# A change to a kernel

A Trainium2 kernel in raw Bass. Each change is traced through the code before it is run; then its result is given, and at the end why.

## The inputs

From the reference program:

~~~python
D_MODEL = 1024
BATCH = 1
SEQ = 256
DEPTH = 2
CHUNK = 64
N_MEM = 256
EPS = 1e-6
MASK_VALUE = -1e30
D_MIX = D_MODEL
HG_HEADS = 4
HG_DIM = D_MIX // 4 // HG_HEADS
D_A = HG_HEADS * HG_DIM
D_B = D_MIX // 4
CONV_W = 3
CONV_GROUPS = 4
D_C = D_MIX - D_A - D_B
MLA_HEADS = 8
MLA_V = D_C // MLA_HEADS
MLA_NOPE = 64
MLA_ROPE = 32
Q_LORA = D_MODEL // 4
KV_LORA = D_MODEL // 8
ROPE_THETA = 10000.0
Q_BLOCK = 128
SPLIT_SIZES = (D_A, D_A, D_A, D_A, D_B, D_B, D_B, Q_LORA, KV_LORA, MLA_ROPE)
D_IN = 4 * D_A + 3 * D_B + Q_LORA + KV_LORA + MLA_ROPE
XA_HEADS = 4
XA_DIM = D_MODEL // XA_HEADS
N_GROUPS = 4
EXPERTS_PER_GROUP = 8
N_EXPERTS = N_GROUPS * EXPERTS_PER_GROUP
TOP_K = 2
D_EXPERT = D_MODEL // 4
kernel_name = 'hybrid_chunk_causal_block'
~~~

The reference program's inputs, by name, type and shape:

~~~text
x: float32 [1, 256, 1024]
mem: float32 [1, 256, 1024]
positions: int32 [1, 256]
norm_mix: float32 [2, 1024]
w_in: float32 [2, 1024, 2208]
hgrn_lower_bounds: float32 [2, 256]
hgrn_norm: float32 [2, 64]
conv_w: float32 [2, 3, 256]
conv_norm: float32 [2, 256]
mla_q_norm: float32 [2, 256]
mla_w_uq: float32 [2, 256, 768]
mla_kv_norm: float32 [2, 128]
mla_w_ukv: float32 [2, 128, 1024]
mla_out_norm: float32 [2, 512]
w_out: float32 [2, 1024, 1024]
norm_cross: float32 [2, 1024]
norm_mem: float32 [2, 1024]
xa_wq: float32 [2, 1024, 1024]
xa_wk: float32 [2, 1024, 1024]
xa_wv: float32 [2, 1024, 1024]
xa_wo: float32 [2, 1024, 1024]
norm_ffn: float32 [2, 1024]
router_group_w: float32 [2, 1024, 4]
router_group_b: float32 [2, 4]
router_expert_w: float32 [2, 4, 1024, 8]
router_expert_b: float32 [2, 4, 8]
expert_w_gate: float32 [2, 32, 1024, 256]
expert_w_up: float32 [2, 32, 1024, 256]
expert_w_down: float32 [2, 32, 256, 1024]
final_norm: float32 [1024]
~~~

## The kernel

This version passes the check below. Parts that the changes do not touch are left out, as marked.

~~~python
from contextlib import ExitStack
import numpy as np
import concourse.bass as bass
from concourse import mybir
F32 = mybir.dt.float32
I32 = mybir.dt.int32
U8 = mybir.dt.uint8
U32 = mybir.dt.uint32
ALU = mybir.AluOpType
ACT = mybir.ActivationFunctionType
AX = mybir.AxisListType
P = 128
L = 2
S = 256
D = 1024
T = S // P
# ... lines 17 to 22 left out
MH, NOPE, ROPE, MV = 8, 64, 32, 64
# ... lines 24 to 26 left out
XH, XD = 4, 256
NG, EG = 4, 8
NE = NG * EG
# ... lines 30 to 32 left out
QUAD = 4
RING = 6
UNIT = 4096
LEVELS = 4
WARM_UP = 10
LEAST_BLOCK = 8
UNIT_DMAS = 1
LOADED = 16 * UNIT_DMAS
# ... lines 41 to 56 left out
def unit_width(n):
    name, w, n0, n1, rows = UNITS[n]
    chunks = {"uq": 2, "ukv": 1}.get(name, KC)
    return chunks * (n1 - n0)
UNIT_AT = [0]
for _n in range(len(UNITS)):
    UNIT_AT.append(UNIT_AT[-1] + P * unit_width(_n))
QUADS_PER_STEP = 1
UNITS_PER_QUAD = 6
STEP_UNITS = QUADS_PER_STEP * UNITS_PER_QUAD
DRAIN = 6
EARLY = 6
EARLY_QUAD = 1
EARLY_ORDER = ((2, 0, 1, 3, 4), (0, 1, 5, 3, 2, 4))
assert STEP_UNITS % RING == 0
MOE_STEPS = NE // QUAD // QUADS_PER_STEP
EXPERT_UNITS = NE // QUAD * UNITS_PER_QUAD
PARTED = [EXPERT_UNITS - 3, EXPERT_UNITS - 2, EXPERT_UNITS - 1]
QUADS = MOE_STEPS * QUADS_PER_STEP
# ... lines 76 to 89 left out
    for at, unit in enumerate(units_in_use_order(lay)):
# ... lines 91 to 109 left out
    return next(n for n, use in enumerate(EARLY_USES) if use[:2] == (lay, k))
# ... lines 111 to 132 left out
    before = RING_ORDER[n - RING][1] if RING <= n < len(RING_ORDER) else None
    return HALVED_BEHIND.index(before) if before in HALVED_BEHIND else None
# ... lines 135 to 150 left out
def shape_tables():
# ... lines 152 to 165 left out
    half = ROPE // 2
# ... lines 167 to 210 left out
def hybrid_trunk(nc, tables, level_masks, a, out):
    with ExitStack() as ctx:
        def sb(name, shape, dt=F32, stack=ctx):
            return stack.enter_context(nc.sbuf_tensor(name, shape, dt))
        def sem(name):
            return ctx.enter_context(nc.semaphore(name))
# ... lines 217 to 225 left out
        result = early[5][:, 0:T * D].rearrange("p (t d) -> p t d", t=T)
# ... lines 227 to 233 left out
        def pm(lay, name):
            x, w = PARAMS[name]
            return ptab[:, lay, x:x + w]
# ... lines 237 to 243 stand in the diff
        nt = sb("nt", [P, 2])
        minus_half = sb("minus_half", [P, 2])
        mem_rs = sb("mem_rs", [P, 2])
# ... lines 247 to 259 left out
        with ExitStack() as st:
# ... lines 261 to 268 left out
            gate = sb("gate", [P, 2, S], F32, st)
            small = sb("small", [P, 64], F32, st)
            with ExitStack() as s1:
# ... lines 272 to 277 left out
                ql = sb("ql", [P, 2, S], F32, s1)
# ... lines 279 to 305 left out
            later_place = sb("later_place", [P, T, NE], F32, st)
        behind_mixer = TABLES["blk64"][0]
        last_gain = [ropeT.rearrange("p a s -> p (a s)"), tab[:, behind_mixer:behind_mixer + D // 2]]
# ... lines 309 to 316 stand in the diff
                  "r_exp": 2, "r_exp_e": 2, "r_chosen": 2, "ffn_rstd": 2, "first_slots": 1,
                  "half_done": 2, "half_kept": 3}
        M = {n: sem(n) for n in counts}
        def in_layer(lay, name, n):
            return lay * counts[name] + n
        pe_job, act_emptied, dve_emptied = sem("pe_job"), sem("act_emptied"), sem("dve_emptied")
        of_experts = ["rounds", "sel_written", "comb_written", "m_gather", "m_up", "m_turn", "m_down", "m_scatter",
                      "xt_ready", "silu", "hid_ready", "turned", "ya_ready", "yv_ready"]
        EXPERTS = [{n: sem(f"{n}{lay}") for n in of_experts} for lay in range(L)]
        LATER_ROUNDS = [{n: sem(f"later_{n}{lay}") for n in [n for n in of_experts if n not in ("rounds", "m_scatter")] + ["places_moved"]} for lay in range(L)]
# ... lines 327 to 330 left out
        early_in = [sem(f"early_in{n}") for n in range(EARLY)]
        unit_free = sem("unit_free")
        early_free = sem("early_free")
        half_free = sem("half_free")
# ... lines 335 to 340 stand in the diff
        xT_in = sem("xT_in")
        tables_in = sem("tables_in")
# ... lines 343 to 362 left out
        first_scaled = sem("first_scaled")
        second_scaled = sem("second_scaled")
        stored = sem("stored")
# ... lines 366 to 369 left out
        def _(sp):
# ... lines 371 to 375 left out
            def load_early(lay, n):
                behind = len(EARLY_ORDER[lay]) - EARLY_ORDER[lay].index(n)
                dst, src = expert_unit(lay, (EARLY_QUAD + 1) * UNITS_PER_QUAD - behind, early[n])
                sp.dma_start(dst, src).then_inc(early_in[n], 16)
            def load_quarter_early(lay, n, quarter):
                behind = len(EARLY_ORDER[lay]) - EARLY_ORDER[lay].index(n)
                dst, src = expert_unit(lay, (EARLY_QUAD + 1) * UNITS_PER_QUAD - behind, early[n])
                x = slice(quarter * UNIT // 4, (quarter + 1) * UNIT // 4)
                sp.dma_start(dst[:, x], src[:, x]).then_inc(early_in[n], 16)
            def static_unit(base, n):
# ... lines 386 to 388 left out
                if before == "in_b" and of == 0:
                    k = UNIT_NUMBER[NEXT_AHEAD]
                    src = fixed_units[1:2, UNIT_AT[k]:UNIT_AT[k + 1]].rearrange("l (p x) -> p (l x)", p=P)
# ... lines 392 to 402 left out
                if before == 0:
                    load_quarter_early(of, 4, 3)
                    sp.wait_ge(M["normed"], in_layer(of, "normed", 6))
                    sp.wait_ge(h_moved, 2 * T * (of + 1))
                    load_quarter_early(of, 4, 1)
                if halved(n) is not None:
                    sp.wait_ge(half_free, len(HALVED_BEHIND) * of + halved(n) + 1)
                    dst, src = expert_unit(lay, name, ring[slot])
                    sp.dma_start(dst[:, 0:UNIT // 2], src[:, 0:UNIT // 2]).then_inc(half_in[halved(n)], 16)
                    sp.wait_ge(unit_free, base + (n + 1))
                    sp.dma_start(dst[:, UNIT // 2:UNIT], src[:, UNIT // 2:UNIT]).then_inc(unit_in[slot], 16)
# ... lines 414 to 422 left out
                if isinstance(name, int):
                    dst, src = expert_unit(lay, name, ring[slot])
                else:
                    k = UNIT_NUMBER[name]
                    dst = ring[slot][:, 0:unit_width(k)]
                    src = fixed_units[lay:lay + 1, UNIT_AT[k]:UNIT_AT[k + 1]].rearrange("l (p x) -> p (l x)", p=P)
                sp.dma_start(dst, src).then_inc(unit_in[slot], 16)
            def load_again(lay, k):
                n = early_buffer(lay, k)
# ... lines 432 to 440 stand in the diff
                for unit in units_of_quads(lay, quads):
                    if PLACED[lay][unit] is None:
                        static_unit(base, RING_AT[unit])
                    elif unit[1] >= (EARLY_QUAD + 1) * UNITS_PER_QUAD:
                        load_again(lay, unit[1])
            def step_units(base, lay, j):
                for u in range(STEP_UNITS):
                    slot = (LATER_ROUNDS_AT[lay] + u) % RING
                    sp.wait_ge(unit_free, base + (LATER_ROUNDS_AT[lay] + u + 1))
                    dst, src = expert_unit(lay, j * STEP_UNITS + u, ring[slot])
                    sp.dma_start(dst, src).then_inc(unit_in[slot], 16)
            sp.wait_ge(unit_free, 1)
            first = fixed_units[0, UNIT_AT[0]:UNIT_AT[1]].rearrange("(p h x) -> p h x", p=P, h=2)
            for n in range(2):
                half = slice(n * KC // 2 * S, (n + 1) * KC // 2 * S)
                sp.dma_start(memN.rearrange("p c s -> p (c s)")[:, half], a["mem_turned"][:, half]).then_inc(memT_in[n], 16)
                sp.dma_start(ring[0][:, half], first[:, n]).then_inc(part_in[0] if n == 0 else unit_in[0], 16)
# ... lines 458 to 478 left out
                            step_units(base_j, lay, j2)
                            sp.reg_add(issued, issued, STEP_UNITS)
# ... lines 481 to 491 stand in the diff
            ring_base = pe.alloc_register("ring_base")
            pe.reg_mov(ring_base, 0)
# ... lines 494 to 498 left out
            def begin(name, of=None):
                of = lay if of is None else of
                n = INDEX[of, name]
                m = last_in_bank(n)
                if m is not None:
                    wait_emptied(JOBS[m][0], JOBS[m][1])
                return bank[JOBS[n][3]]
# ... lines 506 to 509 left out
            def wait_number(base, n):
                pe.wait_ge(unit_in[n % RING], base + LOADED * (n // RING + 1))
            def wait_unit(base, name, of=None):
                wait_number(base, RING_AT[lay if of is None else of, name])
            def transposes(prefix, src, t, halves=(0, 1)):
                pe.wait_ge(M["normed"], in_layer(lay, "normed", {"mix": 0, "cross": 2}[prefix] + t + 1))
# ... lines 516 to 617 left out
            def up(E, q, base, units, free_before, part=range(4), first=False, parted=False):
                for n in part:
# ... lines 620 to 625 left out
                    for c in range(2):
                        if parted and c == 1:
                            pe.wait_ge(part_in[0], LOADED * (lay + 2))
# ... lines 629 to 633 left out
                        if n == 0 and c == 0 and free_before is not None:
                            pe.wait_ge(E["m_down"], q * 2)
# ... lines 636 to 640 left out
            def turn(E, q, odd, free_up, behind_job=None):
# ... lines 642 to 647 left out
                    pe.transpose(of_hid[:, c * P:c * P + P], hid[:, c * P:c * P + P], ident)
                pe.wait_ge(E["comb_written"], q + 1)
                for t in range(T):
# ... lines 651 to 657 stand in the diff
                    number, buffer, loads = units[n]
                    if next_gathered:
                        pe.wait_ge(E["xt_ready"], (q + 1) * 2 + (n + 1))
                    w = down_view(unit_memory(base, number, buffer, loads))
                    for c in range(2):
                        for e in range(QUAD):
# ... lines 664 to 667 left out
                        if n == 1 and c == 0:
                            pe.wait_ge(E["m_down"], q * 2 + 1)
                            pe.sem_inc(freed(units[0][1]), 1)
                    mm.then_inc(E["m_down"], 1)
            def add_rows(E, q, odd, t, n):
                pe.wait_ge(E["ya_ready"] if n == 0 else E["yv_ready"], q + 1)
                mm = pe.matmul(sums(t, n)[:, :], turned[:, 4 * odd + t], yy[:, n * 512:n * 512 + 512],
                               start=False, stop=False, skip_group_check=True)
                if "m_scatter" in E:
                    mm.then_inc(E["m_scatter"], 1)
# ... lines 678 to 697 stand in the diff
                x = slice(j % 2 * S, j % 2 * S + S)
                pe.matmul(sums(t, j // 2)[:, x], turned[:, 4 * (q % 2) + t], yy[:, j * S:j * S + S],
                          start=False, stop=True, skip_group_check=True).then_inc(E["m_scatter"], 1)
            def add_last_quarters(E, j):
                for t in range(T):
                    add_last_quarter(E, j, t)
            def last_down_and_scatter(E, units):
                pe.wait_ge(E["turned"], QUADS)
# ... lines 706 to 709 left out
                add_last_quarters(E, 0)
                if lay < L - 1:
                    last_quarter(E, units, 2)
                    add_last_quarters(E, 1)
                    last_quarter(E, units, 3)
                    add_last_quarters(E, 2)
                    add_last_quarters(E, 3)
# ... lines 717 to 726 stand in the diff
            def spread_rstd(n, diagonals):
                pe.matmul(bank[7][:, n * S:(n + 1) * S], tb("ones"), diagonals, start=True, stop=True).then_inc(rows_turned, 1)
            lay = 0
# ... lines 730 to 732 left out
            o = begin("xk0")
            w = slot_view("xk0")
            for c in range(KC):
                if c % 2 == 0:
                    pe.wait_ge(mem_gained, c // 2 + 1)
                if c == 0:
                    pe.wait_ge(part_in[0], LOADED)
# ... lines 740 to 762 left out
            for lay in range(L):
# ... lines 764 to 926 left out
                for n in range(2):
                    o = begin(f"mo{n}")
                    for t in range(T):
                        for k in range(4):
                            hx = 4 * n + k
                            dst = o[64 * (k % 2):64 * (k % 2) + 64, (k // 2) * S + t * P:(k // 2) * S + (t + 1) * P]
# ... lines 933 to 1015 left out
                def router(o, t, n):
                    after(f"ffn_xt{2 * t + n}")
                    for c in range(4 * n, 4 * n + 4):
                        mm = pe.matmul(o[:, 0:NG + NE], fT[:, c, t * P:t * P + P], w_rout[:, c], start=(c == 0), stop=(c == KC - 1))
                    return mm
                def last_transposes():
                    for half, o in enumerate((begin("ffn_xt3"), opened("xout3"))):
                        if half == 0:
                            pe.wait_ge(M["half_kept"], in_layer(lay, "half_kept", 1))
                        else:
                            wait_emptied(lay, "xout3")
                        for c in (2 * half, 2 * half + 1):
                            mm = pe.transpose(o[:, c % 2 * P:c % 2 * P + P], h[:, 1, (4 + c) * P:(5 + c) * P], ident)
                        mm.then_inc(pe_job if half else M["half_done"], 1)
# ... lines 1030 to 1042 left out
                pe.wait_ge(M["params"], in_layer(lay, "params", 32))
                o = begin("router0")
                router(o, 0, 0)
# ... lines 1046 to 1057 stand in the diff
                pe.wait_ge(M["first_slots"], in_layer(lay, "first_slots", 1))
                wait_emptied(lay, "places0")
                gather_chunks(0, range(KC))
                o = begin("places1")
# ... lines 1062 to 1064 left out
                pe.wait_ge(M["normed"], in_layer(lay, "normed", 6))
# ... lines 1066 to 1071 left out
                def later_rounds(S, r):
                    with pe.If(r > 1):
                        with pe.Fori(MOE_STEPS, r * MOE_STEPS) as step:
                            base_j = pe.snap(ring_base)
                            pe.reg_add(ring_base, ring_base, LOADED * STEP_UNITS // RING)
                            for g in range(QUADS_PER_STEP):
# ... lines 1078 to 1083 left out
                                pe.wait_ge(S["m_down"], q * 2 + 2)
# ... lines 1085 to 1149 left out
        def _(act):
            steps = [0]
            def tick():
                steps[0] += 1
                return 1
            def settle():
                act.wait_ge(M["act_step"], steps[0])
            def job(name, of=None):
                n = INDEX[lay if of is None else of, name]
                act.wait_ge(pe_job, n + 1)
                return bank[JOBS[n][3]]
# ... lines 1161 to 1172 left out
            def sum_squares(src, junk, t, ready=None):
                for n in range(2):
                    if ready:
                        act.wait_ge(dve_emptied, emptied(lay, f"{ready}{2 * t + n}"))
                    half = slice(n * D // 2, (n + 1) * D // 2)
                    act.activation(junk[:, half], src[:, t, half], ACT.Square, scale=D ** -0.5,
                                   accum_out=ss[:, 2 * t + n:2 * t + n + 1]).then_inc(M["sumsq"], 1)
            def sum_squares_by_halves(junk):
                for n in range(2):
                    half = slice(n * D // 2, (n + 1) * D // 2)
# ... lines 1183 to 1199 left out
            def keep_memory(of, name):
# ... lines 1201 to 1205 left out
                else:
                    o = job(name, 0)
                    for t in range(T):
                        act.activation(vv[:, t, S * n:S * n + S], o[:, t * S:(t + 1) * S], ACT.Copy,
                                       scale=mem_rs[:, t:t + 1]).then_inc(M["act_step"], tick())
# ... lines 1211 to 1228 left out
            for t in range(T):
                act.activation(vv[:, t], mrow[:, t], ACT.Square, accum_out=ss[:, t:t + 1]).then_inc(mem_sumsq, 1)
            act.wait_ge(mem_meansq, 1)
            act.activation(nt[:, :], ms[:, :], ACT.Ln).then_inc(mem_rstd, 1)
            act.wait_ge(mem_rstd, 1)
            act.activation(rs0[:, :], nt[:, :], ACT.Exp, scale=-0.5).then_inc(mem_rstd, 1)
            act.wait_ge(mem_scaled, 2)
            act.wait_ge(x_in, 16)
            for lay in range(L):
                E = EXPERTS[lay]
                row = slice(lay, lay + 1)
                act.dma_start(w_rout.rearrange("p c n -> p (c n)"), a["router_w"][row].rearrange("l p n -> p (l n)")).then_inc(M["params"], 16)
                act.dma_start(b_rout[:, :], a["router_b"][row].broadcast_to([P, NG + NE])).then_inc(M["params"], 16)
# ... lines 1242 to 1250 left out
                else:
                    for t in range(T):
                        act.wait_ge(M["normed"], in_layer(lay, "normed", t + 1))
                        for n in range(2):
                            act.activation(h[:, t, 512 * n:512 * n + 512], sums(t, n)[:, :], ACT.Copy).then_inc(h_back, 1)
# ... lines 1256 to 1262 stand in the diff
                def exp_level(lv):
                    act.wait_ge(M["diff"], in_layer(lay, "diff", lv + 1))
                    if lv == 0:
                        act.activation(flat(ql), flat(dl), ACT.Exp).then_inc(M["expdiff"], 1)
                        act.activation(flat(kl), flat(dl), ACT.Exp, scale=-1.0).then_inc(M["expdiff"], 1)
# ... lines 1268 to 1274 stand in the diff
                copy_out("c", flat(cu))
                exp_level(3)
                copy_out("cq", flat(lat[:, 0:2]))
                act.wait_ge(M["qk_state"], in_layer(lay, "qk_state", 1))
                act.wait_ge(pe_job, INDEX[lay, f"lv{LEVELS - 1}o"] + 1)
                act.activation(flat(ql), flat(bcum), ACT.Exp).then_inc(M["act_step"], tick())
                act.activation(flat(kl), flat(dl), ACT.Exp).then_inc(M["expdiff"], 1)
# ... lines 1282 to 1287 left out
                act.activation(rl[:, 0], o[:, 0:S], ACT.Ln, bias=tb("eps"), scale=1.0 / 256).then_inc(M["act_step"], tick())
                act.activation(rl[:, 1], o[:, S:2 * S], ACT.Ln, bias=tb("eps"), scale=1.0 / 128).then_inc(act_emptied, 1)
                settle()
                act.wait_ge(act_emptied, emptied(lay, "latss"))
                act.activation(flat(rl), flat(rl), ACT.Exp, scale=-0.5).then_inc(M["lat_rstd"], 1)
# ... lines 1293 to 1337 left out
                def exponentials(t):
                    for n in range(2 * t, 2 * t + 2):
                        act.wait_ge(M["x_max"], in_layer(lay, "x_max", n + 1))
                        o = job(f"xs{n}")
                        for k in range(2):
                            x = 2 * n + k
                            i = act.activation(pr[:, n // 2, 2 * (n % 2) + k], o[:, k * S:(k + 1) * S], ACT.Exp, bias=xsm[:, x:x + 1],
                                               scale=XD ** -0.5, accum_out=xsm[:, 8 + x:9 + x])
# ... lines 1346 to 1386 left out
                def keep_last_quarter(E, j):
                    act.wait_ge(E["m_down"], (QUADS - 1) * 2 + j + 1)
                    act.activation(yy[:, j * S:j * S + S], bank[j][:, 0:S], ACT.Copy).then_inc(E["ya_ready"], 1)
                def sum_squares_of_sums(E, t, n, x, added, into):
                    act.wait_ge(E["m_scatter"], 4 * (QUADS - 1) + added)
                    act.activation(hn[:, t, 4 * n:4 * n + 4].rearrange("p c k -> p (c k)")[:, x], sums(t, n)[:, x], ACT.Square, scale=D ** -0.5,
                                   accum_out=ss[:, into:into + 1]).then_inc(M["sumsq"], 1)
# ... lines 1394 to 1403 left out
                for q in range(QUADS):
# ... lines 1405 to 1408 left out
                    if q + 1 == QUADS:
# ... lines 1410 to 1415 left out
                        if lay < L - 1:
                            for t in range(T):
                                sum_squares_of_sums(E, t, 1, both, 3 * T + t + 1, 2 * t + 1)
                    else:
                        first_outputs(E, q)
                    if q + 1 == DRAIN:
                        if lay == 0:
                            keep_memory(1, NEXT_IN_QUAD[q])
# ... lines 1424 to 1440 stand in the diff
            def tick():
                steps[0] += 1
                return 1
            def settle():
                dve.wait_ge(M["dve_step"], steps[0])
            def st(i):
                i.then_inc(M["dve_step"], tick())
            def job(name):
                n = INDEX[lay, name]
                dve.wait_ge(pe_job, n + 1)
                return bank[JOBS[n][3]]
# ... lines 1452 to 1454 left out
            def mean_square(k, t):
                dve.wait_ge(M["sumsq"], in_layer(lay, "sumsq", 2 * (k + t + 1) if k else T + t + 1))
                dve.tensor_scalar(ms[:, t:t + 1], ss[:, 2 * t:2 * t + 1], ss[:, 2 * t + 1:2 * t + 2], EPS, ALU.add, ALU.add).then_inc(M["meansq"], 1)
                dve.wait_ge(M["meansq"], in_layer(lay, "meansq", k + t + 1))
                st(dve.tensor_scalar(minus_half[:, t:t + 1], ms[:, t:t + 1], -0.5, None, ALU.mult))
            def refine(k, t):
                col = slice(t, t + 1)
                dve.wait_ge(M["rstd0"], in_layer(lay, "rstd0", k + t + 1))
# ... lines 1463 to 1544 left out
            for lay in range(L):
# ... lines 1546 to 1564 left out
                else:
                    for t in range(T):
# ... lines 1567 to 1570 left out
                        i.then_inc(M["normed"], 1)
# ... lines 1572 to 1583 left out
                for ct in range(2):
                    st(dve.tensor_scalar(dl[:, ct], dl[:, ct], lb_tab[:, 1, lay, ct:ct + 1], lb_tab[:, 0, lay, ct:ct + 1], ALU.mult, ALU.add))
                settle()
# ... lines 1587 to 1593 stand in the diff
                for ct in range(2):
                    st(dve.tensor_tensor_scan(bcum[:, ct], tb("restart"), dl[:, ct], 0.0, ALU.mult, ALU.add))
                settle()
                def differences(lv):
# ... lines 1598 to 1602 left out
                    if lv == 0:
                        dve.tensor_tensor(d4, b4, r4, ALU.subtract).then_inc(M["diff"], 1)
                    else:
                        st(dve.tensor_tensor(d4, b4, r4, ALU.subtract))
                        settle()
                        dve.scalar_tensor_tensor(flat(dl), flat(dl), -1.0, flat(dl), ALU.mult, ALU.min).then_inc(M["diff"], 1)
                def scale_level(lv):
                    dve.wait_ge(M["expdiff"], in_layer(lay, "expdiff", lv + 2))
# ... lines 1611 to 1614 left out
                    dve.tensor_tensor(flat(kl), flat(kh), flat(dl if lv else kl), ALU.mult).then_inc(M["levels_ready"], 1)
                def keep_level(lv):
                    for odd in range(2):
                        o = job(f"lv{lv}{'eo'[odd]}")
# ... lines 1619 to 1621 left out
                differences(0)
                scale_level(0)
                for lv in range(1, LEVELS):
# ... lines 1625 to 1631 stand in the diff
                    scale_level(lv)
                    keep_level(lv - 1)
                    if lv == 3:
                        dve.wait_ge(act_emptied, emptied(lay, "c"))
                        gone(dve.tensor_tensor(flat(cu), flat(cu), job("hc")[:, :], ALU.mult))
                b4 = flat(bcum).rearrange("p (n k) -> p n k", k=CHUNK)
                dve.wait_ge(M["levels_ready"], in_layer(lay, "levels_ready", LEVELS))
# ... lines 1639 to 1641 left out
                dve.sem_inc(M["qk_state"], 1)
                keep_level(LEVELS - 1)
                dve.wait_ge(dve_emptied, emptied(lay, f"lv{LEVELS - 1}o"))
                dve.sem_inc(M["scores_done"], 1)
                dve.wait_ge(M["expdiff"], in_layer(lay, "expdiff", LEVELS + 2))
# ... lines 1647 to 1650 left out
                dve.sem_inc(M["ktok_scaled"], 1)
# ... lines 1652 to 1729 left out
                for t, mp in enumerate((mp0, mp1)):
                    keys = P * (t + 1)
                    per = 4 if t == 0 else 2
                    for n in range(2 if t == 0 else 4):
                        o = job(f"ms{n if t == 0 else 2 + n}")[:, :].rearrange("p (k s) -> p k s", k=per)
                        dst = mp[:, n * per:(n + 1) * per]
# ... lines 1736 to 1810 left out
                def choose(t):
# ... lines 1812 to 1821 left out
                    dve.tensor_tensor(chosen[:, t], oh1[:, t], oh2[:, t], ALU.add).then_inc(M["r_chosen"], 1)
                def first_slots(t, written):
                    o = job(f"places{t}")
                    dve.tensor_tensor(sel[:, t], o[:, 0:QUAD].unsqueeze(2).broadcast_to([P, QUAD, SLOTS]),
                                      tb("slots").unsqueeze(1).broadcast_to([P, QUAD, SLOTS]), ALU.is_equal).then_inc(written, 1)
                def keep_places(t):
                    gone(dve.tensor_copy(place[:, t], job(f"places{t}")[:, 0:NE]))
                def add_last_bank():
                    o = job("xout3")
                    for half in range(2):
                        x = slice(D // 2 + half * S, D // 2 + (half + 1) * S)
                        dve.tensor_tensor(h[:, 1, x], h[:, 1, x], o[:, half * S:(half + 1) * S], ALU.add).then_inc(dve_emptied if half else M["half_kept"], 1)
                def keep_last_transposes():
                    for half, of in enumerate(("ffn_xt3", "xout3")):
# ... lines 1836 to 1839 left out
                        c = slice(4 + 2 * half, 6 + 2 * half)
                        dve.tensor_tensor(fT[:, c, P:2 * P], bank[JOBS[INDEX[lay, of]][3]][:, 0:S].rearrange("p (c s) -> p c s", c=2),
                                          gains[:, 3, c].unsqueeze(2).broadcast_to([P, 2, P]), ALU.mult).then_inc(dve_emptied if half else M["half_kept"], 1)
                logits(0)
                keep_transposes("ffn", 3, 1, (0,))
                choose(0)
# ... lines 1846 to 1852 stand in the diff
                keep_last_transposes()
# ... lines 1854 to 1862 stand in the diff
                def slot_matrix(E, q, places, e):
                    dve.tensor_tensor(sel[:, :], places[:, :, e].unsqueeze(3).broadcast_to([P, T, QUAD, SLOTS]),
                                      tb("slots").unsqueeze(1).unsqueeze(1).broadcast_to([P, T, QUAD, SLOTS]),
# ... lines 1866 to 1872 left out
                def keep_inputs(E, q):
                    for half in range(2):
                        dve.wait_ge(E["m_gather"], q * 2 + (half + 1))
                        dve.tensor_tensor(xT[:, 4 * half:4 * half + 4], bank[half][:, :].rearrange("p (c s) -> p c s", c=4),
                                          gains[:, 3, 4 * half:4 * half + 4].unsqueeze(2).broadcast_to([P, 4, P]), ALU.mult).then_inc(E["xt_ready"], 1)
# ... lines 1878 to 1896 left out
                def keep_last_quarter(E, j):
                    dve.wait_ge(E["m_down"], (QUADS - 1) * 2 + j + 1)
                    dve.tensor_copy(yy[:, j * S:j * S + S], bank[j - 2][:, 0:S]).then_inc(E["yv_ready"], 1)
# ... lines 1900 to 1959 left out
                for q in range(QUADS):
# ... lines 1961 to 1970 left out
                    if q + 1 != QUADS:
                        second_outputs(E, q)
                    else:
                        keep_last_quarter(E, 2)
# ... lines 1975 to 1981 stand in the diff
                        later_rounds(LATER_ROUNDS[lay])
                        slot_matrix(E, DRAIN, place, experts(DRAIN))
                        weighted_slots(E, DRAIN, experts(DRAIN))
# ... lines 1985 to 1996 stand in the diff
                settle()
                st(dve.scalar_tensor_tensor(rs[:, col], nt[:, col], 1.5, rs0[:, col], ALU.add, ALU.mult))
                settle()
                dve.sem_inc(last_rstd, 1)
                dve.scalar_tensor_tensor(result[:, t, D // 2:D], sums(t, 1)[:, :], rs[:, col], last_gain[1], ALU.mult, ALU.mult).then_inc(second_scaled, 1)
# ... lines 2002 to 2021 left out
def reduced_angles(engine, step, dst, positions, angle, turns, part_of, frequency, quarter, halfpi):
# ... lines 2023 to 2027 left out
    src = angle
    for part in (6.28125, 0.0019340515136718750, 2 * np.pi - 6.28125 - 0.0019340515136718750):
        step(engine.tensor_scalar(part_of, turns, -float(part), None, ALU.mult))
        step(engine.tensor_tensor(dst, part_of, src, ALU.add))
        src = dst
# ... lines 2033 to 2036 left out
def pack_params(a):
    def chunks(x, n):
# ... lines 2039 to 2050 left out
def pack_fixed_units(a):
    half = ROPE // 2
# ... lines 2053 to 2064 left out
    for n, (name, w, n0, n1, rows) in enumerate(UNITS):
# ... lines 2066 to 2069 left out
        else:
            x = x.reshape(L, rows_in // P, P, n1 - n0).transpose(0, 2, 1, 3)
        out[:, UNIT_AT[n]:UNIT_AT[n + 1]] = x.reshape(L, -1)
    return out
def pack_expert_units(a):
    nq = NE // QUAD
    out = np.empty((L, nq, UNITS_PER_QUAD, P, UNIT), np.float32)
# ... lines 2077 to 2083 stand in the diff
_PACKED = ["w_in", "mla_w_uq", "mla_w_ukv", "w_out", "xa_wq", "xa_wk", "xa_wv", "xa_wo",
           "expert_w_gate", "expert_w_up", "expert_w_down"]
def kernel(**inputs):
# ... lines 2087 to 2110 left out
~~~

## The check

Each version is built for the chip and then run in the instruction-level simulator with its race detector on. The run must end, and the outputs must be finite and agree with the reference within bounds. A version can fail by a data race, a semaphore race, a deadlock, NaN or inf, wrong values, a read of memory that it has not written, or a refusal by the build. The simulator fills memory that was never written with NaN and refuses most reads of bytes that still belong to an earlier tile.

## Change 1, to the kernel above

~~~diff
--- before.py
+++ after.py
@@ -237,7 +237,7 @@
         lb_raw = ptab[:, :, PARAMS["lb_raw"][0]:PARAM_W]
         lb_tab = sb("lb_tab", [P, 2, L, 2])
         lb_tmp = sb("lb_tmp", [P, 4, 2])
-        ss = sb("ss", [P, 5])
+        ss = sb("ss", [P, 6])
         ms = sb("ms", [P, 2])
         rs0 = sb("rs0", [P, 2])
         rs = sb("rs", [P, 2])
@@ -309,8 +309,8 @@
         bank = [ctx.enter_context(nc.psum_tensor(f"bank{n}", [P, 512], F32)) for n in range(8)]
         def sums(t, n):
             return bank[4 + 2 * t + n]
-        counts = {"params": 32, "act_step": 0, "dve_step": 0, "sumsq": 13, "meansq": 6, "rstd0": 6, "normed": 6, "sig_q": 1,
-                  "sig_g": 1, "fgate": 1, "logf": 1, "diff": LEVELS, "expdiff": LEVELS + 2, "levels_ready": LEVELS, "qk_state": 1, "ktok_scaled": 1,
+        counts = {"params": 32, "act_step": 0, "dve_step": 0, "sumsq": 13, "meansq": 6, "rstd0": 6, "normed": 6, "sigmoids": 2,
+                  "fgate": 1, "logf": 1, "diff": LEVELS, "expdiff": LEVELS + 2, "levels_ready": LEVELS, "qk_state": 1, "ktok_scaled": 1,
                   "state_ready": 1, "scores_done": 1, "o_sum": 1, "hg_sq": 1, "hg_rstd": 1, "conv_yb": 1, "conv_sq": 1,
                   "conv_rstd": 1, "lat_sq": 1, "lat_rstd": 1, "lat_ready": 1, "kp_turned": 1, "mixed": 3, "mla_k": 1, "mla_q": 1,
                   "mla_neg": 2, "mla_exp": 16, "mla_p": 2, "mla_osq": 2, "mla_rstd": 2, "x_max": 4, "x_exp": 8, "x_p": 2,
@@ -335,6 +335,7 @@
         half_in = [sem(f"half_in{n}") for n in range(len(HALVED_BEHIND))]
         ahead_in = sem("ahead_in")
         memT_in = [sem(f"memT_in{n}") for n in range(2)]
+        last_part_in = sem("last_part_in")
         part_in = [sem(f"part_in{n}") for n in range(len(PARTED))]
         mem_in = sem("mem_in")
         x_in = sem("x_in")
@@ -432,9 +433,14 @@
                 sp.wait_ge(early_free, early_freed_by(lay, k))
                 dst, src = expert_unit(lay, k, early[n])
                 if k in PARTED:
-                    for half in range(2):
-                        x = slice(half * UNIT // 2, (half + 1) * UNIT // 2)
-                        sp.dma_start(dst[:, x], src[:, x]).then_inc(part_in[PARTED.index(k)] if half else early_in[n], 16)
+                    whole = k < EXPERT_UNITS - 1
+                    x = slice(0, UNIT // 2)
+                    sp.dma_start(dst[:, x], src[:, x]).then_inc(early_in[n], 16)
+                    x = slice(UNIT // 2, UNIT if whole else 3 * UNIT // 4)
+                    sp.dma_start(dst[:, x], src[:, x]).then_inc(part_in[PARTED.index(k)], 16)
+                    if not whole:
+                        x = slice(3 * UNIT // 4, UNIT)
+                        sp.dma_start(dst[:, x], src[:, x]).then_inc(last_part_in, 16)
                 else:
                     sp.dma_start(dst, src).then_inc(early_in[n], 16)
             def quads_units(base, lay, quads):
@@ -481,11 +487,11 @@
             base = sp.snap(issued)
             quads_units(base, L - 1, range(DRAIN, QUADS))
             rows_out = out.rearrange("b (t p) d -> p (b t) d", p=P)
+            sp.wait_ge(first_scaled, 1)
+            sp.dma_start(rows_out[:, 0, 0:D // 2], result[:, 0, 0:D // 2]).then_inc(stored, 16)
             for t in range(T):
                 sp.wait_ge(second_scaled, t + 1)
                 sp.dma_start(rows_out[:, t, D // 2:D], result[:, t, D // 2:D]).then_inc(stored, 16)
-                sp.wait_ge(first_scaled, t + 1)
-                sp.dma_start(rows_out[:, t, 0:D // 2], result[:, t, 0:D // 2]).then_inc(stored, 16)
             sp.wait_ge(stored, 16 * 2 * T)
         @block.tensor
         def _(pe):
@@ -651,7 +657,7 @@
                     mm = pe.transpose(of_comb[:, t * P:t * P + P], comb[:, t].rearrange("p e s -> p (e s)"), ident)
                 mm.then_inc(E["m_turn"], 1)
             def down_view(unit):
-                return unit.rearrange("p (h e c x) -> p e c h x", h=2, e=QUAD, c=2)
+                return unit.rearrange("p (h c e x) -> p e c h x", h=2, e=QUAD, c=2)
             def down(E, q, base, units, behind_job=None, next_gathered=False):
                 pe.wait_ge(E["turned"], q + 1)
                 for n in range(2):
@@ -678,20 +684,23 @@
             def scatter(E, q, odd, t):
                 for n in range(2):
                     add_rows(E, q, odd, t, n)
-            def last_quarter(E, units, j):
+            def last_quarter(E, units, j, chunks=range(2)):
                 q = QUADS - 1
                 number, buffer, loads = units[j // 2]
                 w = down_view(unit_memory(None, number, buffer, loads))
-                if j % 2:
+                if j % 2 and 0 in chunks:
                     pe.wait_ge(part_in[1 + j // 2], LOADED * (lay + 1))
-                for c in range(2):
+                for c in chunks:
+                    if j == 3 and c == 1:
+                        pe.wait_ge(last_part_in, LOADED * (lay + 1))
                     for e in range(QUAD):
                         mm = pe.matmul(bank[j % 2][32 * e:32 * e + 32, 0:S], turned[:, 2 + c, 32 * e:32 * e + 32], w[:, e, c, j % 2],
                                        start=(c == 0), stop=(c == 1), tile_position=(0, 32 * e))
                     if j == 2 and c == 0:
                         pe.wait_ge(E["m_down"], q * 2 + 2)
                         pe.sem_inc(freed(units[0][1]), 1)
-                mm.then_inc(E["m_down"], 1)
+                if 1 in chunks:
+                    mm.then_inc(E["m_down"], 1)
             def add_last_quarter(E, j, t):
                 q = QUADS - 1
                 pe.wait_ge(E["ya_ready"] if j < 2 else E["yv_ready"], q + j % 2 + 1)
@@ -717,10 +726,10 @@
                 else:
                     last_quarter(E, units, 2)
                     add_last_quarters(E, 1)
-                    last_quarter(E, units, 3)
-                    for t in range(T):
-                        for j in (2, 3):
-                            add_last_quarter(E, j, t)
+                    last_quarter(E, units, 3, (0,))
+                    add_last_quarters(E, 2)
+                    last_quarter(E, units, 3, (1,))
+                    add_last_quarters(E, 3)
             def keep_busy(into, n):
                 for _ in range(n):
                     pe.matmul(bank[into][:, 0:P], ident, tb("before"), start=True, stop=True)
@@ -1046,12 +1055,12 @@
                 router(o, 0, 1).then_inc(pe_job, 1)
                 raw_transposes(1, 0)
                 to_rows("xout", oT, base, 1, 1, range(3, KC))
+                r1 = begin("router1")
+                router(r1, 1, 0)
                 free_unit("xout3")
+                last_transposes()
                 pe.wait_ge(M["r_chosen"], in_layer(lay, "r_chosen", 1))
                 pe.matmul(begin("places0")[:, 0:NE], tb("before"), chosen[:, 0], start=True, stop=True).then_inc(pe_job, 1)
-                last_transposes()
-                r1 = begin("router1")
-                router(r1, 1, 0)
                 last_of_router(r1)
                 keep_busy(2, 3)
                 pe.wait_ge(M["normed"], in_layer(lay, "normed", 5))
@@ -1256,7 +1265,7 @@
                 for name in FIRST_KEYS_VALUES[4:] if lay == 0 else NEXT_BEHIND_LAYER:
                     keep_memory(lay, name)
                 act.activation(flat(dl), job("f")[:, :], ACT.Exp, scale=-1.0).then_inc(act_emptied, 1)
-                act.activation(flat(ql), job("q")[:, :], ACT.Exp, scale=-1.0).then_inc(M["sig_q"], 1)
+                act.activation(flat(ql), job("q")[:, :], ACT.Exp, scale=-1.0).then_inc(M["sigmoids"], 1)
                 copy_out("i", ih.rearrange("p t s -> p (t s)"))
                 act.wait_ge(M["fgate"], in_layer(lay, "fgate", 1))
                 act.activation(flat(dl), flat(dl), ACT.Ln).then_inc(M["logf"], 1)
@@ -1268,7 +1277,7 @@
                     else:
                         act.activation(flat(dl), flat(dl), ACT.Exp).then_inc(M["expdiff"], 1)
                 exp_level(0)
-                act.activation(flat(gate), job("g")[:, :], ACT.Exp, scale=-1.0).then_inc(M["sig_g"], 1)
+                act.activation(flat(gate), job("g")[:, :], ACT.Exp, scale=-1.0).then_inc(M["sigmoids"], 1)
                 exp_level(1)
                 copy_out("b", flat(cb))
                 exp_level(2)
@@ -1424,17 +1433,21 @@
                         later_rounds(LATER_ROUNDS[lay])
             def last_tile_rstd(t):
                 if t == 0:
-                    act.wait_ge(M["meansq"], in_layer(L, "meansq", 1))
-                act.wait_ge(M["sumsq"], in_layer(L, "sumsq", T + t + 1))
-                act.activation(nt[:, t:t + 1], ss[:, 2 * t + 1:2 * t + 2], ACT.Ln, bias=ms[:, t:t + 1]).then_inc(M["act_step"], tick())
+                    act.wait_ge(M["meansq"], in_layer(L, "meansq", 2))
+                act.wait_ge(M["sumsq"], in_layer(L, "sumsq", 2 * T + t + 1))
+                act.activation(nt[:, t:t + 1], ss[:, 4 + t:5 + t], ACT.Ln, bias=ms[:, t:t + 1]).then_inc(M["act_step"], tick())
                 settle()
                 act.activation(rs0[:, t:t + 1], nt[:, t:t + 1], ACT.Exp, scale=-0.5).then_inc(M["rstd0"], 1)
             for t in range(T):
-                sum_squares_of_sums(EXPERTS[L - 1], t, 1, slice(0, 2 * S), 2 * T + 2 * t + 2, 2 * t + 1)
+                sum_squares_of_sums(EXPERTS[L - 1], t, 1, slice(0, S), 2 * T + t + 1, 2 * t + 1)
+            for t in range(T):
+                sum_squares_of_sums(EXPERTS[L - 1], t, 1, slice(S, 2 * S), 3 * T + t + 1, 4 + t)
                 last_tile_rstd(t)
             for t in range(T):
                 act.wait_ge(last_rstd, t + 1)
                 act.activation(result[:, t, 0:D // 2], result[:, t, 0:D // 2], ACT.Copy, scale=rs[:, t:t + 1]).then_inc(first_scaled, 1)
+            act.wait_ge(first_scaled, T)
+            act.dma_start(out.rearrange("b (t p) d -> p (b t) d", p=P)[:, 1, 0:D // 2], result[:, 1, 0:D // 2]).then_inc(stored, 16)
         @block.vector
         def _(dve):
             steps = [0]
@@ -1587,7 +1600,7 @@
                 st(dve.tensor_scalar(flat(dl), flat(dl), 1e-6, 1.0, ALU.max, ALU.min))
                 settle()
                 dve.tensor_scalar(flat(kh), flat(dl), -1.0, 1.0, ALU.mult, ALU.add).then_inc(M["fgate"], 1)
-                dve.wait_ge(M["sig_q"], in_layer(lay, "sig_q", 1))
+                dve.wait_ge(M["sigmoids"], in_layer(lay, "sigmoids", 1))
                 inverse_of_one_more(flat(ql))
                 gone(dve.tensor_tensor(flat(qh), flat(ql), job("q")[:, :], ALU.mult))
                 dve.wait_ge(M["logf"], in_layer(lay, "logf", 1))
@@ -1625,7 +1638,7 @@
                     dve.wait_ge(M["levels_ready"], in_layer(lay, "levels_ready", lv))
                     differences(lv)
                     if lv == 1:
-                        dve.wait_ge(M["sig_g"], in_layer(lay, "sig_g", 1))
+                        dve.wait_ge(M["sigmoids"], in_layer(lay, "sigmoids", 2))
                         inverse_of_one_more(flat(gate))
                         gone(dve.tensor_tensor(flat(gate), flat(gate), job("g")[:, :], ALU.mult))
                         dve.wait_ge(dve_emptied, emptied(lay, "g"))
@@ -1846,7 +1859,6 @@
                 dve.wait_ge(M["sumsq"], in_layer(lay, "sumsq", 11))
                 st(dve.tensor_scalar(minus_half[:, 1:2], ss[:, 2:3], EPS, None, ALU.add))
                 add_last_bank()
-                first_slots(0, M["first_slots"])
                 settle()
                 dve.wait_ge(M["sumsq"], in_layer(lay, "sumsq", 12))
                 dve.tensor_tensor(ms[:, 1:2], minus_half[:, 1:2], ss[:, 4:5], ALU.add).then_inc(M["meansq"], 1)
@@ -1854,9 +1866,10 @@
                 dve.wait_ge(M["meansq"], in_layer(lay, "meansq", 6))
                 dve.wait_ge(M["sumsq"], in_layer(lay, "sumsq", 13))
                 st(dve.tensor_scalar(minus_half[:, 1:2], ss[:, 3:4], ms[:, 1:2], -0.5, ALU.add, ALU.mult))
-                keep_places(0)
                 refine(4, 1)
                 dve.sem_inc(M["ffn_rstd"], 1)
+                first_slots(0, M["first_slots"])
+                keep_places(0)
                 logits(1)
                 choose(1)
                 ne = QUADS_PER_STEP * QUAD
@@ -1975,7 +1988,7 @@
                         if lay == L - 1:
                             dve.wait_ge(last_gain_in, 32)
                             for t in range(T):
-                                dve.wait_ge(M["sumsq"], in_layer(L, "sumsq", t + 1))
+                                dve.wait_ge(E["m_scatter"], 4 * (QUADS - 1) + T + t + 1)
                                 st(dve.tensor_tensor(result[:, t, 0:D // 2], sums(t, 0)[:, :], last_gain[0], ALU.mult))
                         keep_last_quarter(E, 3)
                     if q + 1 == DRAIN:
@@ -1985,12 +1998,16 @@
                         keep_inputs(E, DRAIN)
                         dve.wait_ge(E["comb_written"], DRAIN + 1)
                         slot_matrix(E, DRAIN + 1, place, experts(DRAIN + 1))
+            dve.wait_ge(M["sumsq"], in_layer(L, "sumsq", T))
             dve.tensor_scalar(ms[:, :], ss[:, 0:4:2], EPS, None, ALU.add).then_inc(M["meansq"], 1)
             dve.wait_ge(M["meansq"], in_layer(L, "meansq", 1))
+            dve.wait_ge(M["sumsq"], in_layer(L, "sumsq", 2 * T))
+            dve.tensor_tensor(ms[:, :], ms[:, :], ss[:, 1:4:2], ALU.add).then_inc(M["meansq"], 1)
+            dve.wait_ge(M["meansq"], in_layer(L, "meansq", 2))
             for t in range(T):
                 col = slice(t, t + 1)
-                dve.wait_ge(M["sumsq"], in_layer(L, "sumsq", T + t + 1))
-                st(dve.tensor_scalar(minus_half[:, col], ss[:, 2 * t + 1:2 * t + 2], ms[:, col], -0.5, ALU.add, ALU.mult))
+                dve.wait_ge(M["sumsq"], in_layer(L, "sumsq", 2 * T + t + 1))
+                st(dve.tensor_scalar(minus_half[:, col], ss[:, 4 + t:5 + t], ms[:, col], -0.5, ALU.add, ALU.mult))
                 dve.wait_ge(M["rstd0"], in_layer(L, "rstd0", t + 1))
                 settle()
                 st(dve.tensor_scalar(nt[:, col], rs0[:, col], rs0[:, col], minus_half[:, col], ALU.mult, ALU.mult))
@@ -2077,7 +2094,7 @@
     for k, name in enumerate(("expert_w_gate", "expert_w_up")):
         x = a[name].reshape(L, nq, QUAD, 4, 2, P, FE).transpose(0, 1, 3, 5, 4, 2, 6)
         out.reshape(L, nq, UNITS_PER_QUAD, P, 2, 2, QUAD, FE)[:, :, 0:4, :, :, k] = x
-    x = a["expert_w_down"].reshape(L, nq, QUAD, 2, P, 2, 2, S).transpose(0, 1, 5, 4, 6, 2, 3, 7)
+    x = a["expert_w_down"].reshape(L, nq, QUAD, 2, P, 2, 2, S).transpose(0, 1, 5, 4, 6, 3, 2, 7)
     out[:, :, 4:6] = x.reshape(L, nq, 2, P, UNIT)
     return out.reshape(L * EXPERT_UNITS, P, UNIT)
 _INS = ["x", "mem", "positions", "final_norm"]
~~~

### Trace

1. The hunks in order.
- `ss` grows from [P, 5] to [P, 6].
- `sig_q` and `sig_g` merge into `sigmoids`, count 2. New semaphore `last_part_in`.
- `load_again`: unit 47 (EXPERT_UNITS − 1, with 8 quads × 6 units) loads as half, quarter, quarter.
- SP stores: the t = 0 first half moves ahead; the t = 1 first half leaves SP.
- `down_view` and `pack_expert_units` swap c and e.
- `last_quarter` takes `chunks`; the last layer splits j = 3 round `add_last_quarters(E, 2)`.
- PE: `router1` begins earlier, `last_transposes` moves ahead of `places0`. DVE: `first_slots(0)` and `keep_places(0)` move behind `ffn_rstd`.
- ACT: the final sums of squares for n = 1 split into two halves, into `ss` columns 1, 3 and 4, 5; ACT issues one store.
- DVE: the `last_gain[0]` multiply now waits on `m_scatter` instead of `sumsq`; a second `meansq` step is added.

2. Layout. The source axes are (L, nq, e, c, p, n, h, S). The transpose (0, 1, 5, 4, 6, 3, 2, 7) gives (L, nq, n, p, h, c, e, S), which is `"p (h c e x)"` with x = 4096/16 = 256. The output order `p e c h x` is unchanged, so `w[:, e, c, j % 2]` picks the same weights. Packer and view agree.

3. Split load. For unit 47, h = 1 is columns 2048–4095: c = 0 is 2048–3071 (`part_in[2]`), c = 1 is 3072–4095 (`last_part_in`). In `last_quarter`, j = 3, c = 0 waits `part_in[2] >= 16(lay+1)`; c = 1 waits `last_part_in >= 16(lay+1)`. Layer 0 calls with both chunks and takes both waits. One DMA per layer raises each semaphore by 16. Units 45 and 46 are `whole` and load as before.

4. The open accumulation group. Between chunk 0 and chunk 1 of j = 3 in `bank[1]`, `add_last_quarters(E, 2)` writes `sums(t, 1)`, banks 5 and 7, with `start=False`. No `start=True` matmul reaches bank 1 in that gap. `m_down` still rises once for j = 3, after c = 1. DVE's `keep_last_quarter(E, 2)` needs `m_down >= 17`, given by j = 2, so the `yv_ready >= 8` wait on PE is met before chunk 1.

5. `sigmoids`. ACT raises it once for q and once for g, in program order. DVE waits 2·lay + 1 and 2·lay + 2: 1, 2, 3, 4. One engine increments, and the values match the old two counters.

6. New `m_scatter` values in the last layer, base 4·7 = 28: j = 0 gives 29, 30; j = 1 gives 31, 32; j = 2 gives 33, 34; j = 3 gives 35, 36. ACT's first halves wait 28 + 4 + t + 1 = 33, 34 (j = 2, columns 0–255). The second halves wait 35, 36 (j = 3). Both match for data.

7. `sumsq` in "layer L", base 26. The n = 0 sums give 27, 28 (their call lies in left-out lines; the unchanged `ss[:, 0:4:2]` read and the old waits at t + 1 fix the count). First halves give 29, 30 into columns 1, 3; second halves 31, 32 into columns 4, 5. DVE waits 28, then 30, then 31 and 32 per tile; ACT's `last_tile_rstd` waits `meansq >= 14` and 31, 32. The sum `ms = ss0 + EPS + ss1`, plus `ss[4 + t]`, covers all 1024 columns. `ss[:, 5]` is written through `accum_out` before its read at 32.

8. Stores. SP issues one first half and two second halves; ACT issues the other first half after `first_scaled >= 2`. Total 64, equal to `16 * 2 * T`. The single wait is on the full count, so sharing `stored` is sound.

9. PE and DVE reorder. PE: router1 part 0, `last_transposes`, `places0`, `last_of_router`. DVE: `add_last_bank` gives `half_kept` and empties `xout3` before anything that needs `places0`; `choose(0)` comes earlier still. `first_slots(0)` then waits for `places0`, which PE reaches after `last_transposes`. No cycle appears in the printed lines. The `pe_job` increments change order (`ffn_xt3`'s increment now precedes `places0`), and the `dve_emptied` order changes too. The job table behind `INDEX` and `emptied` is left out.

10. The removed wait. The old line `dve.wait_ge(M["sumsq"], in_layer(L, "sumsq", t + 1))` held the DVE read of `sums(t, 0)` (banks 4 and 6) until ACT had finished its n = 0 sum of squares for tile t. `sum_squares_of_sums` reads `sums(t, n)[:, x]`, so that ACT instruction reads the same bank, all 128 partitions. The new line waits `m_scatter >= 28 + 2 + t + 1`, which is 31 and 32.

11. What releases ACT's n = 0 read? It needs j = 0 and j = 1 added for tile t, so `m_scatter` at 31 and 32 as well. One PE increment therefore releases both the ACT read and the DVE read of bank 4 at t = 0, and of bank 6 at t = 1.

12. Does another DVE wait order the two reads? Ahead of the multiply stand `keep_last_quarter(E, 2)` (`m_down >= 17`) and `last_gain_in >= 32`. The first is raised by PE at the end of j = 2, before `add_last_quarters(E, 1)`, so before ACT can even start these reads. The second counts DMA increments. The new `sumsq >= 28` wait comes only after the loop, behind the multiplies. On ACT no printed wait refers to DVE's `dve_step` here. The Trainium skill, page "PSUM — Partial Sum Buffer", states that two different engines on one bank and quadrant at once raise a collision, a ScalarE read against a VectorE read included, and that colliding readers can get wrong data. The pair is unordered.

13. The split n = 1 read raises a second question. ACT's first-half read of `sums(0, 1)[:, 0:256]`, bank 5, starts at `m_scatter >= 33`. PE later writes `sums(0, 1)[:, 256:512]`, the same bank, in `add_last_quarter(E, 3, 0)`, which waits only `yv_ready >= 9`. That comes from DVE's `keep_last_quarter(E, 3)`, after the multiplies, which now carry no `sumsq` wait. Nothing printed makes PE wait for `sumsq` 29 or 30. The same page says disjoint columns of one bank still collide. The old code read bank 5 only after both quarters had landed (`m_scatter` at 2T + 2t + 2). So a PE write and an ACT read on banks 5 and 7 are also unordered. Layer 0 reads `both` halves after j = 3 and is not affected.

14. Weighing. Layout, split load, counts and stores close. The job-table question in step 9 rests on unseen lines and would show earlier, in layer 0, as a hang or wrong wait; the printed lines give no evidence of it. Steps 12 and 13 find two unordered cross-engine accesses to one PSUM bank in the last layer, with no semaphore chain on any schedule: ACT against DVE on banks 4 and 6 first, then ACT against PE on banks 5 and 7. The remaining doubt is whether the detector judges PSUM by bank or by bytes; these pairs are read with read, and disjoint columns. The forecast is a PSUM bank conflict, a data race.

Verdict before the run: it fails with a data race (chance of passing: 40 in 100).

### Result

The version failed with a data race.

~~~text
PsumBankConflict: PSUM bank conflict (core 0): Activation READ(bank4) and the earlier DVE READ(bank4) both use PSUM bank 4, partitions 0-31, and nothing orders them: the earlier instruction is DVE instruction #554 and engine Activation is only synchronized with DVE instructions through #552.
Prior Instruction I-6522 : DVE TensorTensor wait:S[m_scatter1]>=31 out=[dt.float32@early5_set:[[4096, 128], [1, 512]]] in=[dt.float32@bank4_set:[[512, 128], [1, 512]], dt.float32@ropeT_set:[[512, 128], [1, 512]]] op=AluOpType.mult  update:S[dve_step]++1
Current Instruction I-5202 : ACT Activation wait:S[m_scatter1]>=31 out=[dt.float32@hn_set:[[2048, 128], [1, 512]], dt.float32@ss_set:[[6, 128], [1, 1]]] in=[dt.float32@bank4_set:[[512, 128], [1, 512]], 0, 0.03125, 0] func=ActivationFunctionType.Square  update:S[sumsq]++1
~~~

## Trying a fix

Steps 10 to 12 found it: I-5202 (ACT) and I-6522 (DVE) both wait only for `m_scatter1` >= 31 and read bank4. DVE needs its `sumsq` wait back. Step 13's pair, ACT against PE on banks 5 and 7, needs a `sumsq` wait on PE.

~~~diff
--- before.py
+++ after.py
@@ -730,5 +730,7 @@
                     add_last_quarters(E, 2)
                     last_quarter(E, units, 3, (1,))
-                    add_last_quarters(E, 3)
+                    for t in range(T):
+                        pe.wait_ge(M["sumsq"], in_layer(L, "sumsq", T + t + 1))
+                        add_last_quarter(E, 3, t)
             def keep_busy(into, n):
                 for _ in range(n):
@@ -1989,5 +1991,5 @@
                             dve.wait_ge(last_gain_in, 32)
                             for t in range(T):
-                                dve.wait_ge(E["m_scatter"], 4 * (QUADS - 1) + T + t + 1)
+                                dve.wait_ge(M["sumsq"], in_layer(L, "sumsq", t + 1))
                                 st(dve.tensor_tensor(result[:, t, 0:D // 2], sums(t, 0)[:, :], last_gain[0], ALU.mult))
                         keep_last_quarter(E, 3)
~~~

DVE waits for `sumsq` 27 and 28, so each multiply follows ACT's read and, through it, PE's `m_scatter` 31 or 32. PE waits for 29 and 30 before writing banks 5 and 7. ACT reaches those after `m_scatter` 33 and 34, which PE has already given, so no cycle forms. The count of two n = 0 sums rests on left-out lines. A hidden value error from the reordered jobs remains possible, but the run got past both routers. Chance of passing: 87 in 100.

The patched version passed the check.

The pass bears out the restored `sumsq` wait on banks 4 and 6; the patched version was not run on a chip. The patch cures the fault and keeps the split sums. It gives up the overlap of the DVE multiply with ACT's n = 0 read, and that of PE's j = 3 adds with ACT's first-half reads of banks 5 and 7. PE's waits for 29 and 30 order step 13's pair; they hold only the j = 3 adds, since the j = 2 adds to the same banks come before them. No run tested that hunk alone, so its need rests on the reading in step 13. The count under these values rests on left-out lines.

## Why change 1 failed

The rule comes from the Trainium skill, page "PSUM — Partial Sum Buffer": two engines on one bank and quadrant at once collide, read against read included. Before the change, the `sumsq` wait held each multiply until ACT's read of the same bank had completed. By that page a chip on which the two reads overlap raises the collision error and can return wrong data (not run).

The trace in hindsight. Steps 10 to 12 decided it. One clause of step 9 is not borne out by the printed lines: "the `dve_emptied` order changes too". `first_slots(0)` raises `first_slots`, and `keep_places(0)` moves only past `refine(4, 1)`, whose body is partly left out, and the `ffn_rstd` increment, so the printed `dve_emptied` increments keep their order. The `pe_job` order does change. Steps 7 and 11 rested on left-out lines for ACT's n = 0 call; the message confirms its wait at 31 for t = 0. The doubt in step 14 is settled for read against read on the same columns: the message reports the pair by bank and quadrant. The disjoint-column pair of step 13 was never reported: the first run stopped before it, and the patched version orders it. The job-table doubt of step 9 is settled in the simulator: the patched version keeps that reorder and passed, values included.

To carry over. When a wait on another reader's semaphore is swapped for a wait on the producer's, check whether both readers touch the same PSUM bank and quadrant. A wait that looks needless for data may be what keeps ScalarE and VectorE reads of one bank apart.
